# A change to a kernel

A Trainium2 kernel in Tile. Each change is traced through the code before it is run; then its result is given, and at the end why.

## The inputs

From the reference program:

~~~python
D_MODEL = 1024
BATCH = 1
SEQ = 1024
DEPTH = 2
DEC_BATCH = 8
DEC_SEQ = 1
PAST_LEN = 4096
PAGE_SIZE = 128
HEAD_DIM = 64
MIX_WIDTH = 384
N_GROUPS = MIX_WIDTH // HEAD_DIM
N_BRANCH = 4
CONV_WIDTH = 3
SWA_WINDOW = 128
SWA_Q_HEADS = 6
SWA_KV_HEADS = 2
SWA_REP = SWA_Q_HEADS // SWA_KV_HEADS
CHUNK = 128
DIL_GROUPS = ((128, 1), (512, 4), (2048, 16))
DIL_HEADS = N_GROUPS // len(DIL_GROUPS)
BLOCK = 128
ROPE_THETA = 10000.0
EPS = 1e-6
NEG_INF = -1e30
SPLIT_SIZES = (MIX_WIDTH, MIX_WIDTH, MIX_WIDTH, MIX_WIDTH,
               SWA_Q_HEADS * HEAD_DIM, SWA_KV_HEADS * HEAD_DIM, SWA_KV_HEADS * HEAD_DIM, MIX_WIDTH,
               MIX_WIDTH, MIX_WIDTH, MIX_WIDTH,
               MIX_WIDTH, MIX_WIDTH, MIX_WIDTH, MIX_WIDTH)
IN_COLS = sum(SPLIT_SIZES)
SPLIT_POINTS = tuple(int(s) for s in np.cumsum(SPLIT_SIZES)[:-1])
kernel_name = "hybrid_parallel_gated_mixers_step"
_drawn_inputs = setup_inputs
def setup_inputs(seed: int = 0) -> dict:
    key = jax.random.key(seed)
    ks = jax.random.split(key, 19)
    def nrm(k, shape, scale):
        return scale * jax.random.normal(k, shape, jnp.float32)
    n_swa = min(SWA_WINDOW, PAST_LEN)
    dil_rows = [min(w, PAST_LEN) for w, _ in DIL_GROUPS]
    return {
        "x_prompt": nrm(ks[0], (BATCH, SEQ, D_MODEL), 1.0),
        "x_sample": nrm(ks[1], (DEC_BATCH, DEC_SEQ, D_MODEL), 1.0),
        "state_conv": nrm(ks[2], (DEPTH, DEC_BATCH, CONV_WIDTH - 1, MIX_WIDTH), 0.5),
        "cache_swa_kv": nrm(ks[3], (DEPTH, DEC_BATCH, n_swa, 2, SWA_KV_HEADS, HEAD_DIM), 1.0),
        "cache_dil1_kv": nrm(ks[4], (DEPTH, DEC_BATCH, dil_rows[0], 2, DIL_HEADS, HEAD_DIM), 1.0),
        "cache_dil4_kv": nrm(ks[5], (DEPTH, DEC_BATCH, dil_rows[1], 2, DIL_HEADS, HEAD_DIM), 1.0),
        "cache_dil16_kv": nrm(ks[6], (DEPTH, DEC_BATCH, dil_rows[2], 2, DIL_HEADS, HEAD_DIM), 1.0),
        "norm_g": 1.0 + nrm(ks[7], (DEPTH, D_MODEL), 0.05),
        "w_in": nrm(ks[8], (DEPTH, D_MODEL, IN_COLS), D_MODEL ** -0.5),
        "conv_w": nrm(ks[9], (DEPTH, CONV_WIDTH, MIX_WIDTH), CONV_WIDTH ** -0.5),
        "attn_sinks": nrm(ks[10], (DEPTH, SWA_Q_HEADS), 1.0),
        "v_ln_g": 1.0 + nrm(ks[11], (DEPTH, MIX_WIDTH), 0.05),
        "v_ln_b": nrm(ks[12], (DEPTH, MIX_WIDTH), 0.02),
        "w_spatial": nrm(ks[13], (DEPTH, N_GROUPS, CHUNK, CHUNK), 0.5 * CHUNK ** -0.5),
        "b_spatial": 1.0 + nrm(ks[14], (DEPTH, N_GROUPS, CHUNK), 0.1),
        "w_branch": nrm(ks[15], (DEPTH, N_BRANCH, MIX_WIDTH, D_MODEL), MIX_WIDTH ** -0.5),
        "w_merge": nrm(ks[16], (DEPTH, D_MODEL, N_BRANCH * D_MODEL), D_MODEL ** -0.5),
        "w_out": nrm(ks[17], (DEPTH, D_MODEL, D_MODEL), D_MODEL ** -0.5),
        "final_norm_g": 1.0 + nrm(ks[18], (D_MODEL,), 0.05),
    }
def setup_inputs(seed=0):
    import zlib
    import numpy as np
    out = dict(_drawn_inputs(seed))
    spreads = {}
    factors = {'attn_sinks': 8.0, 'v_ln_b': 2.903}
    for name, (base, spread) in spreads.items():
        noise = np.random.default_rng([zlib.crc32(name.encode()), seed]).standard_normal(out[name].shape)
        drawn = base * np.exp(spread * noise) if base else spread * noise
        out[name] = __import__('jax').numpy.asarray(drawn.astype(out[name].dtype))
    for name, factor in factors.items():
        out[name] = (out[name] * factor).astype(out[name].dtype)
    return out
~~~

## The kernel

This version passes the check below. Parts that the changes do not touch are left out, as marked.

~~~python
from contextlib import ExitStack
import concourse.bass as bass
import concourse.tile as tile
from concourse import mybir
from concourse._compat import with_exitstack
F32 = mybir.dt.float32
F32R = mybir.dt.float32r
AF = mybir.ActivationFunctionType
ALU = mybir.AluOpType
AX = mybir.AxisListType
P = 128
DM = 1024
KT = 8
SEQ = 1024
NS = 8
T = SEQ + NS
CH = 344
NCH = 3
MIX = 384
IN_COLS = 5248
EPS = 1e-6
GROUPS = ((0, 3), (3, 6), (6, 8))
(A_B, A_C, A_H, A_G, S_Q, S_K, S_V, S_G, C_U, C_V, C_G, D_Q, D_K, D_V, D_G) = (
    0, 384, 768, 1152, 1536, 1920, 2048, 2176, 2560, 2944, 3328, 3712, 4096, 4480, 4864)
DIL = (1, 4, 16)
ROWS = (128, 512, 2048)
@with_exitstack
def kernel_body(ctx: ExitStack, tc: tile.TileContext, i, o, c):
    nc = tc.nc
    pe, act, dve, pool, sp = nc.tensor, nc.scalar, nc.vector, nc.gpsimd, nc.sync
    cp = ctx.enter_context(tc.tile_pool(name="cp", bufs=1))
    wp = ctx.enter_context(tc.tile_pool(name="wp", bufs=4))
    sl = ctx.enter_context(tc.tile_pool(name="sl", bufs=34))
    tp = ctx.enter_context(tc.tile_pool(name="tp", bufs=2))
    sm = ctx.enter_context(tc.tile_pool(name="sm", bufs=1))
    dr = ctx.enter_context(tc.tile_pool(name="dr", bufs=1, space=bass.MemoryType.DRAM))
    psA = ctx.enter_context(tc.tile_pool(name="psA", bufs=3, space=bass.MemoryType.PSUM))
    psS = ctx.enter_context(tc.tile_pool(name="psS", bufs=1, space=bass.MemoryType.PSUM))
    psM = ctx.enter_context(tc.tile_pool(name="psM", bufs=3, space=bass.MemoryType.PSUM))
    def slot(name, dt=F32):
        return sl.tile([P, T], dt, tag="slot", name=name)
    def claim(t):
        pool.memset(t[0:1], 0.0)
        return t
    def dec(shape, name):
        return sl.tile(shape, F32, tag="dec", name=name, bufs=3)
    def pacc():
        return psA.tile([P, 512], F32, tag="acc", name="acc")
    def pscore():
        return psS.tile([P, 2, 512], F32, tag="sc", name="sc")
    def pmisc():
        return psM.tile([P, 512], F32, tag="ms", name="ms")
    def ctmp(name):
        return tp.tile([P, CH], F32, tag="ct", name=name, bufs=4)
    def dscr(name, shape):
        return dr.tile(shape, F32, tag=name, name=name)
# ... lines 57 to 59 left out
    def mark(ins):
        marks.append(ins.ins)
        for x in [x for x in late if x[0] <= len(marks)]:
            late.remove(x)
            x[1]()
    def later(n, f):
        late.append((len(marks) + n, f))
    def store_later(n, dst, src):
        later(n, lambda: load(dst, src, 1))
    def load(dst, src, dist):
        d_ = sp.dma_start(dst, src)
        if len(marks) >= dist:
            tc.add_manual_dep(d_.ins, marks[-dist].name, nosync, reason="prefetch distance")
    ident = cp.tile([P, P], F32, name="ident")
    sp.dma_start(ident, c["ident"])
    band = cp.tile([P, 256], F32, name="band")
    blk2 = cp.tile([P, P], F32, name="blk2")
    onesm = cp.tile([P, P], F32, name="onesm")
    pool.memset(onesm, 1.0)
    halfsel = cp.tile([P, 2], F32, name="halfsel")
# ... lines 80 to 82 left out
    epst = cp.tile([P, 1], F32, name="epst")
    pool.memset(epst, EPS)
    gcol = cp.tile([P, 2, KT], F32, name="gcol")
    def blkcols(n):
        return slice(NS + P * n, NS + P * (n + 1))
    pieces = []
    def flat(ap):
        return ap.rearrange("r t h d -> (r t h d)")
    def flatcopy(dst, src, n):
        pieces.append((dst.rearrange("(q n) -> q n", q=16), src.rearrange("(q n) -> q n", q=16)))
# ... lines 93 to 110 left out
    def copy_piece():
        nload[0] += 1
        if pieces and nload[0] > 8:
            load(*pieces.pop(), 2)
    def split_w(shape, dmas):
        raw = wp.tile(list(shape), F32, tag="wr", name="wr", bufs=2)
        for sel, src in dmas:
            load(sel(raw), src, 4)
        hi = wp.tile(list(shape), F32R, tag="wh", name="wh", bufs=4)
        act.activation(hi, raw, AF.Copy)
        lo = wp.tile(list(shape), F32R, tag="wl", name="wl", bufs=4)
        pool.tensor_tensor(lo, raw, hi.bitcast(F32), op=ALU.subtract)
        return hi, lo
    def win_cols(l, c0, n):
        return i["w_in"][l, :, c0:c0 + n].rearrange("(k p) m -> p k m", p=P)
    def w_std(src, kt):
        r = split_w([P, kt, P], [(lambda t: t, src)])
        copy_piece()
        return r
    def w_pair(l, c0, j):
        r = split_w([P, KT, P], [
            (lambda t: t[:, :, 0:64], win_cols(l, c0 + 64 * j, 64)),
            (lambda t: t[:, :, 64:128], win_cols(l, c0 + 192 + 64 * j, 64))])
        copy_piece()
        return r
    def mm_cols(ps, w, kt, xh, xl, cs, first):
        hi, lo = w
        n = cs.stop - cs.start
        for k in range(kt):
            mm = pe.matmul(ps[:, :n], hi[:, k], xh[k][:, cs], start=(k == 0), stop=False)
            if k == 0 and first:
                mark(mm)
            pe.matmul(ps[:, :n], hi[:, k], xl[k][:, cs], start=False, stop=False)
            pe.matmul(ps[:, :n], lo[:, k], xh[k][:, cs], start=False, stop=(k == kt - 1))
    def mm_chunk(ps, w, kt, xh, xl, ch):
        mm_cols(ps, w, kt, xh, xl, slice(ch * CH, (ch + 1) * CH), kt == KT and ch == 0)
    between = []
    def fm_tile(w, kt, xh, xl, consumer):
        for ch in range(NCH):
            ps = pacc()
            mm_chunk(ps, w, kt, xh, xl, ch)
            consumer(ch, slice(ch * CH, (ch + 1) * CH), ps[:, :CH])
            if between:
                between.pop(0)()
    xres = [dscr(f"xres{l}", [KT, P, T]) for l in range(2)]
    def new_h(l):
        return [[slot(f"h{l}{a}_{k}", F32R) for k in range(KT)] for a in "hl"]
    def split_x(l, k, cs, x, h, on_dve=True):
        g, hi, lo = gcol[:, l, k:k + 1], h[0][k][:, cs], h[1][k][:, cs]
        act.activation(hi, x, AF.Identity, scale=g)
        if on_dve:
            dve.scalar_tensor_tensor(lo, x, g, hi.bitcast(F32), op0=ALU.mult, op1=ALU.subtract)
        else:
            w = x.shape[1]
            xg = tp.tile([P, 392], F32, tag="sq", name="xg", bufs=2)
            act.activation(xg[:, :w], x, AF.Identity, scale=g)
            pool.tensor_tensor(lo, xg[:, :w], hi.bitcast(F32), op=ALU.subtract)
    def square_acc(acc, x, first, eng):
        if first:
            act.activation(acc, x, AF.Square)
        else:
            w = x.shape[1]
            sq = tp.tile([P, 392], F32, tag="sq", name="sq", bufs=2)
            act.activation(sq[:, :w], x, AF.Square)
            eng.tensor_tensor(acc, acc, sq[:, :w], op=ALU.add)
    xin = []
    def load_x(n0, n1):
        for n in range(n0, n1):
            xb = slot(f"xin{n}") if n < 5 else dec([P, T], f"xin{n}")
            sp.dma_start(xb[:, :DM], i["x_prompt"][0, n * P:(n + 1) * P, :])
            xin.append(xb)
# ... lines 182 to 193 left out
    fcol = cp.tile([P, KT], F32, name="fcol")
# ... lines 195 to 216 left out
    sq0 = sm.tile([P, 9], F32, tag="sq0", name="sq0")
# ... lines 218 to 221 left out
    for l in range(2):
        def rope_products(ws, qs):
            for ch in range(NCH):
                for w, q in zip(ws, qs):
                    ps = pacc()
                    mm_chunk(ps, w, KT, hh, hl, ch)
                    act.activation(q[:, ch * CH:(ch + 1) * CH], ps[:, :CH], AF.Copy)
            return qs
        def rope(q, out=None):
            qs = slot("qs")
            for a in range(4):
# ... lines 233 to 235 left out
            pool.tensor_tensor(qs, qs, sinT, op=ALU.mult)
            if out is None:
                dve.tensor_tensor(q, q, qs, op=ALU.add)
                return q
# ... lines 240 to 244 left out
        def rope_tile(w, name):
            return rope(rope_products([w], [slot(name)])[0])
# ... lines 247 to 252 left out
        rr, rtok = slot("rr"), sm.tile([P, 9], F32, tag="rtok", name="rtok", bufs=2)
# ... lines 254 to 263 left out
        for n0, n1 in ((8, 9), (0, 4), (4, 8)):
            ps = pmisc()
            M = NS if n0 == 8 else P
            for n in range(n0, n1):
                dg = sm.tile([P, P], F32, tag="dg", name="dg", bufs=2)
                dve.tensor_scalar(dg[:M, :M], ident[:M, :M], rtok[:M, n:n + 1], None, op0=ALU.mult)
                pe.matmul(ps[:, (n - n0) * P:(n - n0) * P + M], onesm[:M], dg[:M, :M], start=True, stop=True)
            cs = slice(0, NS) if n0 == 8 else slice(NS + n0 * P, NS + n1 * P)
# ... lines 272 to 275 left out
        cw = sm.tile([P, 3, 3], F32, tag="cw", name="cw")
        for t in range(3):
            load(cw[:, :, t], i["conv_w"][l, t].rearrange("(j p) -> p j", p=P), 2)
        nsink = sm.tile([P, 3, 2], F32, tag="nsink", name="nsink")
        sink6 = sm.tile([P, 6], F32, tag="sink6", name="sink6")
        load(sink6, i["attn_sinks"][l].partition_broadcast(P), 2)
        dve.tensor_scalar(nsink, sink6.rearrange("p (h j) -> p j h", h=2), -1.0, None, op0=ALU.mult)
        ws0 = sm.tile([P, 3], F32, tag="ws0", name="ws0")
        bview = i["b_spatial"][l].rearrange("(j h) t -> h j t", h=2)
# ... lines 285 to 287 left out
        def tm_group(srcs, kk, consumer):
            N = sum(n for _, n in srcs)
            ws = []
            for k0 in range(0, KT, kk):
                dmas = []
                c0 = 0
                for col, n in srcs:
                    src = i["w_in"][l, k0 * P:(k0 + kk) * P, col:col + n].rearrange("(k p) m -> p k m", p=P)
                    dmas.append((lambda t, c0=c0, n=n: t[:, :, c0:c0 + n], src))
                    c0 += n
                ws.append(split_w([P, kk, N], dmas))
                copy_piece()
            for n in list(range(8)) + [8]:
                cols = blkcols(n) if n < 8 else slice(0, NS)
                M = P if n < 8 else NS
# ... lines 303 to 315 left out
        def tm_v(srcs, off):
            vn = [sl.tile([P, 4, 256], F32, tag="slot", name=f"vn{off}{q}") for q in range(2)]
            def vdst(n):
                return vn[n // 4][:, n % 4] if n < 8 else vsam[:, off:off + 256]
            def ev(n, M, ps):
                act.activation(vdst(n), ps, AF.Identity, scale=rtok[:M, n:n + 1])
                if n < 8:
                    act.dma_start(vscr[n * P:(n + 1) * P, off:off + 256], vdst(n))
# ... lines 324 to 338 left out
        cvt = [sl.tile([P, 2, MIX], F32, tag="slot", name=f"cv{q}") for q in range(4)]
        lnst = sm.tile([P, 9, 6], F32, tag="lnst", name="lnst")
        lnmv = sm.tile([P, 9, 2], F32, tag="lnmv", name="lnmv")
        dve.memset(lnmv, 1.0)
        def cdst(n):
            return cvt[n // 2][:, n % 2] if n < 8 else cvs
        def ev_c(n, M, ps):
            act.activation(cdst(n), ps, AF.Identity, scale=rtok[:M, n:n + 1])
            dve.bn_stats(lnst[:M, n], cdst(n))
            dve.bn_aggr(lnmv[:M, n], lnst[:M, n])
# ... lines 349 to 351 left out
        def load_v(a):
            t = dec([P, 8, P], f"v{a}")
            src = vscr[:, a * P:(a + 1) * P]
            if a < 2:
                load(t, src.rearrange("(n i) c -> i n c", i=P), 2)
            elif a == 2:
                v = src.rearrange("(b i r) c -> b i r c", b=2, i=P, r=4)
                tv = t.rearrange("p (r b) c -> p r b c", b=2)
                for b in range(2):
                    load(tv[:, :, b], v[b], 2)
            else:
                load(t, src.rearrange("(t u) c -> t u c", u=8), 2)
            return t
# ... lines 365 to 372 left out
        for n in range(9):
            M = P if n < 8 else NS
            if n == 0:
                lnr = sm.tile([P, 9], F32, tag="lnr", name="lnr")
# ... lines 377 to 408 left out
        def cache_k(kt, nm, d=1):
            dst = o[nm][l, 0, :, 0].rearrange("t h d -> t (h d)")
            nb = dst.shape[0] // P
            if d == 1:
                blks = list(range(8 - nb, 8))
                dsts = [dst[n * P:(n + 1) * P, :] for n in range(nb)]
            elif d == 4:
                blks = [2 * r + 1 for r in range(4)]
                dv = dst.rearrange("(i r) c -> r i c", r=4)
                dsts = [dv[r] for r in range(4)]
            else:
                blks = list(range(8))
                dv = dst.rearrange("(i u) c -> u i c", u=8)
                dsts = [dv[u] for u in range(8)]
            kx = sl.tile([P, 8, P], F32, tag="slot", name="kx")
            for n0 in range(0, nb, 4):
                m = min(4, nb - n0)
                ps = pmisc()
                for n in range(m):
                    pe.transpose(ps[:, n * P:(n + 1) * P], kt[:, blkcols(blks[n0 + n])], ident)
                act.activation(kx[:, n0:n0 + m], ps[:, :m * P].rearrange("p (n c) -> p n c", c=P), AF.Copy)
            for n in range(nb):
                act.dma_start(dsts[n], kx[:, n])
            ps = pmisc()
            pe.transpose(ps[:NS, :P], kt[:, 0:NS], ident)
            kr = sm.tile([NS, P], F32, tag="kr", name="kr", bufs=2)
            act.activation(kr, ps[:NS, :P], AF.Copy)
            dst = o[nm.replace("_p", "_s")]
            dst = dst[l, :, dst.shape[2] - 1, 0].rearrange("b h d -> b (h d)")
            act.dma_start(dst, kr)
        class Unit:
            def __init__(self, qs, ks, nk, mask, vs, mx, den, soft, out):
                self.qs, self.ks, self.nk, self.mask, self.vs = qs, ks, nk, mask, vs
                self.mx, self.den, self.soft, self.out = mx, den, soft, out
        def attend(units):
            pinned = [False]
            def pin(ins):
                if pinned[0]:
                    tc.keep_in_program_order(ins)
                pinned[0] = True
            def scores(pair):
                ps = pscore()
                for a, u in enumerate(pair):
                    for h in range(2):
                        pin(pe.matmul(ps[:, h, a * 256:a * 256 + u.nk], u.qs[h], u.ks[h], start=True, stop=True))
                return ps
            def soften(pair, ps):
                for a, u in enumerate(pair):
                    u.s = tp.tile([P, 2, 256], F32, tag="s", name="s", bufs=2)
                    for h in range(2):
                        dve.tensor_tensor_reduce(u.s[:, h, :u.nk], ps[:, h, a * 256:a * 256 + u.nk], u.mask,
                                                 scale=0.125, scalar=-3e38, op0=ALU.add, op1=ALU.max,
                                                 accum_out=u.mx[:, h:h + 1])
                    u.soft(u)
            def transposed(pair):
                for u in reversed(pair):
                    kb = u.nk // P
                    ps = pmisc()
                    for h in (1, 0):
                        for b in range(kb):
                            pin(pe.transpose(ps[:, (h * kb + b) * P:(h * kb + b + 1) * P],
                                             u.s[:, h, b * P:(b + 1) * P], ident))
                    u.pt = tp.tile([P, 512], F32, tag="pt", name="pt")
                    act.activation(u.pt[:, :2 * u.nk], ps[:, :2 * u.nk], AF.Copy)
            def results(pair):
                po = pmisc()
                for a, u in enumerate(pair):
                    kb = u.nk // P
                    for b in range(kb):
                        for h in range(2):
                            pin(pe.matmul(po[h * 64:(h + 1) * 64, a * P:(a + 1) * P], u.vs[b][h],
                                          u.pt[:, (h * kb + b) * P:(h * kb + b + 1) * P],
                                          start=(b == 0), stop=(b == kb - 1)))
                for a, u in enumerate(pair):
                    act.activation(u.out, po[:, a * P:(a + 1) * P], AF.Copy)
            pairs = [units[n:n + 2] for n in range(0, len(units), 2)]
            ps = scores(pairs[0])
            for n, pair in enumerate(pairs):
                soften(pair, ps)
# ... lines 488 to 491 left out
                if n + 1 < len(pairs):
                    ps = scores(pairs[n + 1])
            pinned[0] = False
            results(pairs[-1])
        def exps(u, negm):
            for h in range(2):
                act.activation(u.s[:, h, :u.nk], u.s[:, h, :u.nk], AF.Exp, bias=negm[:, h:h + 1],
                               accum_out=u.den[:, h:h + 1])
        def halves(t, sel):
            return [t[h * 64:(h + 1) * 64][sel] for h in range(2)]
        cache_k(kB, "swa_p")
        qBs = []
        for j in range(4):
            t = sm.tile([P, NS], F32, tag=f"qbs{j}", name=f"qbs{j}")
            dve.tensor_copy(t, (qB + [kB])[j][:, 0:NS])
            qBs.append(t)
        OB = [slot(f"OB{j}") for j in range(3)]
        for t in OB:
            claim(t[:, 0:1])
        vB = load_v(0)
        stB = sm.tile([P, 8, 3, 4], F32, tag="stB", name="stB")
        units = []
        for n in range(8):
            nk = 256 if n else P
            mask = band if n else band[:, P:256]
            kcols = slice(NS + P * (n - 1), NS + P * (n + 1)) if n else blkcols(0)
            ks = halves(kB, (slice(None), kcols))
            kbs = (n - 1, n) if n else (n,)
            vs = [[vB[:, b, h * 64:(h + 1) * 64] for h in range(2)] for b in kbs]
            for j in range(3):
                def soft(u, j=j):
                    negm = u.mx
                    dve.scalar_tensor_tensor(negm, u.mx, -1.0, nsink[:, j], op0=ALU.mult, op1=ALU.min)
                    exps(u, negm)
                    es = sm.tile([P, 2], F32, tag="es", name="es", bufs=4)
                    dve.tensor_tensor(es, negm, nsink[:, j], op=ALU.subtract)
                    act.activation(es, es, AF.Exp)
                    dve.tensor_tensor(es, es, u.den, op=ALU.add)
                    dve.reciprocal(es, es)
                    for h in range(2):
                        dve.tensor_scalar(u.s[:, h, :u.nk], u.s[:, h, :u.nk], es[:, h:h + 1], None, op0=ALU.mult)
                st = stB[:, n, j]
                units.append(Unit(halves(qB[j], (slice(None), blkcols(n))), ks, nk, mask, vs, st[:, 0:2], st[:, 2:4],
                                  soft, OB[j][:, blkcols(n)]))
        attend(units)
        class Decode:
            def __init__(self, kind):
                self.kind, self.isB = kind, kind == "B"
                self.sd = sm.tile([P, 3, 2, NS], F32, tag="sd" + kind, name="sd")
                self.new = sm.tile([NS, 3, 2], F32, tag="new" + kind, name="new")
                self.qscr = dscr(f"qscr{kind}{l}", [3, NS, P])
            def load_c(self, j, part):
                nm = "cache_swa_kv" if self.isB else f"cache_dil{DIL[j]}_kv"
                d = 1 if self.isB else DIL[j]
                t = dec([P, NS, P], f"c{self.kind}{part}")
                src = i[nm][l].rearrange("b (r q) t h d -> r q t b (h d)", q=d)[:, 0, part]
                load(t, src, 2)
                return t
            def scores(self, j, q, k):
                if j == 0 or not self.isB:
                    self.kc = self.load_c(j, 0)
                ps = pmisc()
                pe.transpose(ps[:NS, :P], q, ident)
                qr = sm.tile([NS, P], F32, tag="kr", name="qr", bufs=2)
                dve.tensor_copy(qr, ps[:NS, :P])
                sp.dma_start(self.qscr[j], qr)
                qb = dec([P, NS, P], "qb")
                sp.dma_start(qb, self.qscr[j].rearrange("b c -> (b c)").partition_broadcast(P))
                pool.tensor_tensor(qb, qb, self.kc, op=ALU.mult)
                dve.tensor_reduce(self.sd[:, j].rearrange("p h b -> p b h"),
                                  qb.rearrange("p b (h d) -> p b h d", h=2), axis=AX.X, op=ALU.add)
                qk = sm.tile([P, NS], F32, tag="qk", name="qk")
                dve.tensor_tensor(qk, q, k, op=ALU.mult)
                pe.matmul(ps[:NS, P:P + 2], qk, halfsel, start=True, stop=True)
                dve.tensor_scalar(self.new[:, j], ps[:NS, P:P + 2], 0.125, None, op0=ALU.mult)
            def finish(self, O):
                return decode_finish(self, O)
        def decode_finish(D, O):
            isB, sd = D.isB, D.sd
            sx = sl.tile([NS, 3, 2, P + 1], F32, tag="slot", name="sx")
            dve.tensor_copy(sx[:, :, :, P], D.new)
            for h in range(2):
                ps = pmisc()
                for j in range(3):
                    pe.transpose(ps[:NS, j * P:(j + 1) * P], sd[:, j, h], ident)
                dve.tensor_scalar(sx[:, :, h, 0:P], ps[:NS, :3 * P].rearrange("p (j k) -> p j k", j=3), 0.125, None,
                                  op0=ALU.mult)
            m = sm.tile([NS, 3, 2], F32, tag="dm", name="dm")
            den = sm.tile([NS, 3, 2], F32, tag="dden", name="dden")
            wt = sm.tile([NS, 3, 2], F32, tag="dw", name="dw")
            dve.tensor_reduce(m, sx, axis=AX.X, op=ALU.max)
            if isB:
                dve.scalar_tensor_tensor(m, m, -1.0, nsink[:NS], op0=ALU.mult, op1=ALU.min)
                dve.tensor_scalar(m, m, -1.0, None, op0=ALU.mult)
            dve.tensor_tensor(sx, sx, m.unsqueeze(3).to_broadcast([NS, 3, 2, P + 1]), op=ALU.subtract)
            act.activation(sx, sx, AF.Exp)
            dve.tensor_reduce(den, sx, axis=AX.X, op=ALU.add)
            if isB:
                dve.tensor_tensor(wt, m, nsink[:NS], op=ALU.add)
                act.activation(wt, wt, AF.Exp, scale=-1.0)
                dve.tensor_tensor(den, den, wt, op=ALU.add)
                dve.reciprocal(wt, den)
            else:
                mm = sm.tile([NS, 2], F32, tag="dmm", name="dmm")
                dve.tensor_tensor(mm, m[:, 0], m[:, 1], op=ALU.max)
                dve.tensor_tensor(mm, mm, m[:, 2], op=ALU.max)
                dve.tensor_tensor(m, m, mm.unsqueeze(1).to_broadcast([NS, 3, 2]), op=ALU.subtract)
                act.activation(wt, m, AF.Exp)
                dve.tensor_tensor(den, den, wt, op=ALU.mult)
                dve.tensor_tensor(mm, den[:, 0], den[:, 1], op=ALU.add)
                dve.tensor_tensor(mm, mm, den[:, 2], op=ALU.add)
                dve.reciprocal(mm, mm)
                dve.tensor_tensor(wt, wt, mm.unsqueeze(1).to_broadcast([NS, 3, 2]), op=ALU.mult)
            dve.tensor_tensor(sx, sx, wt.unsqueeze(3).to_broadcast([NS, 3, 2, P + 1]), op=ALU.mult)
            ps = pmisc()
            for j in range(3):
                for h in range(2):
                    pe.transpose(ps[:, (j * 2 + h) * NS:(j * 2 + h + 1) * NS], sx[:, j, h, 0:P], ident[:NS, :NS])
            pd = sm.tile([P, 3, 2, NS], F32, tag="pd", name="pd")
            dve.tensor_copy(pd.rearrange("p j h b -> p (j h b)"), ps[:, :48])
            pn = sm.tile([NS, 3, 2, NS], F32, tag="pn", name="pn")
            dve.tensor_tensor(pn.rearrange("p j h b -> p (j h) b"), sx.rearrange("p j h k -> p (j h) k")[:, :, P].unsqueeze(2).to_broadcast([NS, 6, NS]),
                              ident[:NS, :NS].unsqueeze(1).to_broadcast([NS, 6, NS]), op=ALU.mult)
            vc = [D.load_c(j, 1) for j in range(1 if isB else 3)]
            def values(j0):
                js = range(3) if isB else range(j0, j0 + 1)
                po = pmisc()
                pov = po[:, :len(js) * NS].rearrange("p (j b) -> p j b", b=NS)
                def part(h):
                    hs = slice(h * 64, (h + 1) * 64)
                    pnj, pdj = pn[:, js.start:js.stop, h], pd[:, js.start:js.stop, h]
                    vo = h * 64 if isB else P + P * j0 + h * 64
                    pe.matmul(pov[hs], vsam[:, vo:vo + 64], pnj, start=True, stop=False)
                    for b in range(NS):
                        pe.matmul(pov[hs, :, b], vc[j0][:, b, hs], pdj[:, :, b], start=False, stop=(b == NS - 1))
                    if h:
                        for j in js:
                            dve.tensor_copy(O[j][:, 0:NS], pov[:, j - j0])
                between.extend([lambda: part(0), lambda: part(1)])
            return values
        def ev_silu(y):
            def f(ch, cs, ps):
                g, t = ctmp("g"), ctmp("th")
                dve.tensor_tensor(g, ps, rr[:, cs], op=ALU.mult)
                act.activation(t, g, AF.Tanh, scale=0.5)
                dve.scalar_tensor_tensor(t, t, 1.0, g, op0=ALU.add, op1=ALU.mult)
                pool.tensor_tensor(y[:, cs], y[:, cs], t, op=ALU.mult)
            return f
        def ev_mul(y):
            def f(ch, cs, ps):
                dve.tensor_tensor(y[:, cs], y[:, cs], ps, op=ALU.mult)
            return f
        yscr = [dscr(f"yscr{l}_{n}", [3, P, T]) for n in range(3)]
        for j in range(3):
            fm_tile(w_std(win_cols(l, C_U + P * j, P), KT), KT, hh, hl, ev_mul(yC[j]))
            fm_tile(w_std(win_cols(l, C_G + P * j, P), KT), KT, hh, hl, ev_silu(yC[j]))
            store_later(1, yscr[2][j], yC[j])
        yA = [None] * 3
        def conv_a(j, rows):
            y, z = slot(f"yA{j}"), slot("z")
            yA[j] = y
            def ev_copy(ch, cs, ps, z=z):
                dve.tensor_tensor(z[:, cs], ps, rr[:, cs], op=ALU.mult)
            fm_tile(w_std(win_cols(l, A_C + P * j, P), KT), KT, hh, hl, ev_copy)
            rows()
            pool.tensor_tensor(z, z, rr, op=ALU.mult)
            fm_tile(w_std(win_cols(l, A_H + P * j, P), KT), KT, hh, hl, ev_mul(z))
            stt = sm.tile([16, P], F32, tag="kr", name="stt", bufs=2)
            load(stt, i["state_conv"][l, :, :, j * P:(j + 1) * P].rearrange("b r c -> (b r) c"), 2)
            ps = pmisc()
            pe.transpose(ps[:, 0:16], stt, ident[:16, :16])
            pe.transpose(ps[:NS, P:2 * P], z[:, 0:NS], ident)
            pe.transpose(ps[:2, 2 * P:3 * P], z[:, T - 2:T], ident)
            s2 = sm.tile([P, NS, 2], F32, tag="s2", name="s2")
            dve.tensor_copy(s2.rearrange("p b r -> p (b r)"), ps[:, 0:16])
            zos = sm.tile([NS, P], F32, tag="kr", name="zos", bufs=2)
            act.activation(zos, ps[:NS, P:2 * P], AF.Copy)
            act.dma_start(o["conv_s"][l, :, 1, j * P:(j + 1) * P], zos)
            zop = sm.tile([2, P], F32, tag="kr", name="zop", bufs=2)
            act.activation(zop, ps[:2, 2 * P:3 * P], AF.Copy)
            act.dma_start(o["conv_p"][l, 0, :, j * P:(j + 1) * P], zop)
            dve.tensor_scalar(y, z, cw[:, j, 2:3], None, op0=ALU.mult)
            for t, d in ((1, 1), (0, 2)):
                dve.scalar_tensor_tensor(y[:, NS + d:T], z[:, NS:T - d], cw[:, j, t:t + 1], y[:, NS + d:T],
                                         op0=ALU.mult, op1=ALU.add)
                dve.scalar_tensor_tensor(y[:, 0:NS], s2[:, :, t], cw[:, j, t:t + 1], y[:, 0:NS],
                                         op0=ALU.mult, op1=ALU.add)
            pool.tensor_tensor(y, y, rr, op=ALU.mult)
        def gate_a(j):
            in_a(j)
            out_a(j)
        def in_a(j):
            fm_tile(w_std(win_cols(l, A_B + P * j, P), KT), KT, hh, hl, ev_mul(yA[j]))
        def out_a(j):
            y = yA[j]
            fm_tile(w_std(win_cols(l, A_G + P * j, P), KT), KT, hh, hl, ev_silu(y))
            store_later(1, yscr[0][j], y)
        OD = []
        dqs, dks = [], []
        sscr = dscr(f"sscr{l}", [SEQ, 12])
        def branch_d(g):
            dk, dq = slot(f"dk{g}"), slot(f"dq{g}")
            claim(dk[:, 0:1])
            claim(dq[:, 0:1])
            d = (1, 4, 8)[g]
            rope_products([w_std(win_cols(l, D_K + P * g, P), KT)], [dk])
            dk = rope(dk, (slot("dkp"), d) if g else None)
            rope_products([w_std(win_cols(l, D_Q + P * g, P), KT)], [dq])
            dq = rope(dq, (slot("dqp"), d) if g else None)
            for nm, src, lst in (("dqs", dq, dqs), ("dks", dk, dks)):
                t = sm.tile([P, NS], F32, tag=f"{nm}{g}", name=f"{nm}{g}")
                dve.tensor_copy(t, src[:, 0:NS])
                lst.append(t)
            vg = load_v(1 + g)
            og = slot(f"OD{g}")
            claim(og[:, 0:1])
            OD.append(og)
            std = sm.tile([P, 8, 4], F32, tag="std", name="std")
            units = []
            def soft(u):
                negm = sm.tile([P, 2], F32, tag="es", name="negm", bufs=4)
                dve.tensor_scalar(negm, u.mx, -1.0, None, op0=ALU.mult)
                exps(u, negm)
            for u in range(8):
                if g == 0:
                    n = u
                    nk = 256 if n else P
                    mask = band if n else band[:, P:256]
                    kc = slice(NS + P * (n - 1), NS + P * (n + 1)) if n else blkcols(0)
                    qv = [t[:, blkcols(n)] for t in halves(dq, slice(None))]
                    kv_ = [t[:, kc] for t in halves(dk, slice(None))]
                    kbs = (n - 1, n) if n else (n,)
                    vs = [[vg[:, b, h * 64:(h + 1) * 64] for h in range(2)] for b in kbs]
                    oview = og[:, blkcols(n)]
                elif g == 1:
                    r, b = u // 2, u % 2
                    nk = 256 if b else P
                    mask = band if b else band[:, P:256]
                    qv = [t[:, blkcols(2 * r + b)] for t in halves(dq, slice(None))]
                    kv_ = [t[:, NS + 2 * r * P:NS + 2 * r * P + nk] for t in halves(dk, slice(None))]
                    vs = [[vg[:, r * 2 + b_, h * 64:(h + 1) * 64] for h in range(2)] for b_ in range(b + 1)]
                    oview = og[:, NS:].rearrange("p (i r) -> p r i", r=4)[:, r, b * P:(b + 1) * P]
                else:
                    nk = P
                    mask = blk2
                    qv = [t[:, blkcols(u)] for t in halves(dq, slice(None))]
                    kv_ = [t[:, blkcols(u)] for t in halves(dk, slice(None))]
                    vs = [[vg[:, u, h * 64:(h + 1) * 64] for h in range(2)]]
                    oview = og[:, NS:].rearrange("p (i u) -> p u i", u=8)[:, u]
                units.append(Unit(qv, kv_, nk, mask, vs, std[:, u, 0:2], std[:, u, 2:4], soft, oview))
            attend(units)
            if g == 0:
                act.dma_start(sscr.rearrange("(n i) c -> i n c", i=P)[:, :, 0:4], std)
            elif g == 1:
                sv = sscr.rearrange("(b i r) c -> r i b c", b=2, i=P, r=4)
                for r in range(4):
                    act.dma_start(sv[r][:, :, 4:8], std[:, 2 * r:2 * r + 2])
            else:
                act.dma_start(sscr.rearrange("(t u) c -> t u c", u=8)[:, :, 8:12], std)
            return lambda: cache_k(dk, f"dil_p{g}", d)
        def gate_d(j):
            sg = slot(f"sg{j}")
            fm_tile(w_std(win_cols(l, D_G + P * j, P), KT), KT, hh, hl, ev_gate(sg))
            return sg
        def ev_gate(sg):
            def f(ch, cs, ps):
                g, t = ctmp("g"), ctmp("th")
                dve.tensor_tensor(g, ps, rr[:, cs], op=ALU.mult)
                act.activation(t, g, AF.Tanh, scale=0.5)
                dve.scalar_tensor_tensor(sg[:, cs], t, 1.0, g, op0=ALU.add, op1=ALU.mult)
            return f
        decD = Decode("D")
        conv_a(0, branch_d(0))
        in_a(0)
        conv_a(1, lambda: None)
        decD.scores(0, dqs[0], dks[0])
        decB = Decode("B")
        for j in range(3):
            decB.scores(j, qBs[j], qBs[3])
        decB.finish(OB)(0)
        out_a(0)
        for j in range(3):
            fm_tile(w_pair(l, S_G, j), KT, hh, hl, ev_silu(OB[j]))
            store_later(1, yscr[1][j], OB[j])
        rows = branch_d(1)
        in_a(1)
        rows()
        decD.scores(1, dqs[1], dks[1])
        out_a(1)
        conv_a(2, branch_d(2))
        decD.scores(2, dqs[2], dks[2])
        sg0 = gate_d(0)
        values_d = decD.finish(OD)
        al = sm.tile([P, 8, 3, 4], F32, tag="al", name="al", bufs=1)
        sp.dma_start(al.rearrange("p n g c -> p n (g c)"), sscr.rearrange("(n i) c -> i n c", i=P))
        mx = sm.tile([P, 8, 2], F32, tag="mx", name="mx", bufs=1)
        ew = sm.tile([P, 8, 3, 2], F32, tag="ew", name="ew", bufs=1)
        dw = sm.tile([P, 8, 3, 2], F32, tag="dwp", name="dwp", bufs=1)
        dve.tensor_tensor(mx, al[:, :, 0, 0:2], al[:, :, 1, 0:2], op=ALU.max)
        dve.tensor_tensor(mx, mx, al[:, :, 2, 0:2], op=ALU.max)
        dve.tensor_tensor(ew, al[:, :, :, 0:2], mx.unsqueeze(2).to_broadcast([P, 8, 3, 2]), op=ALU.subtract)
        act.activation(ew, ew, AF.Exp)
        dve.tensor_tensor(dw, ew, al[:, :, :, 2:4], op=ALU.mult)
        dve.tensor_tensor(mx, dw[:, :, 0], dw[:, :, 1], op=ALU.add)
        dve.tensor_tensor(mx, mx, dw[:, :, 2], op=ALU.add)
        dve.reciprocal(mx, mx)
        dve.tensor_tensor(ew, ew, mx.unsqueeze(2).to_broadcast([P, 8, 3, 2]), op=ALU.mult)
        ps = pmisc()
        pe.transpose(ps[:48, :P], ew.rearrange("p n g e -> p (n g e)"), ident)
        ewt = sm.tile([48, P], F32, tag="kr", name="ewt", bufs=2)
        dve.tensor_copy(ewt, ps[:48, :P])
        ascr = dscr(f"ascr{l}", [48, P])
        sp.dma_start(ascr, ewt)
        av = ascr.rearrange("(n g e) i -> g e n i", n=8, g=3, e=2)
        for g in range(3):
            at = sl.tile([P, 8, P], F32, tag="slot", name="at")
            claim(at[:, 0, 0:1])
            for e in range(2):
                sp.dma_start(at[e * 64:(e + 1) * 64], av[g, e].partition_broadcast(64))
            dve.tensor_tensor(OD[g][:, NS:], OD[g][:, NS:], at.rearrange("p n i -> p (n i)"), op=ALU.mult)
        gate_a(2)
        def load_y(n):
            r = [dec([P, T], f"y{n}{j}") for j in range(3)]
            for j in range(3):
                load(r[j], yscr[n][j], 1)
            return r
        ynext = load_y(2)
        for j in range(3):
            values_d(j)
        sgs = [sg0, gate_d(1), gate_d(2)]
        yD = [dec([P, T], f"yD{j}") for j in range(3)]
        for j in range(3):
            pool.tensor_tensor(yD[j], OD[j], sgs[j], op=ALU.mult)
        mg = [None] * KT
        mh, ml = [None] * KT, [None] * KT
        def split_m(m, ch):
            cs = slice(ch * CH, (ch + 1) * CH)
            act.activation(mh[m][:, cs], mg[m][:, cs], AF.Copy)
            dve.tensor_tensor(ml[m][:, cs], mg[m][:, cs], mh[m].bitcast(F32)[:, cs], op=ALU.subtract)
        order = (2, 3, 1, 0)
        for bi, n in enumerate(order):
            yh, yl = [], []
            yy = ynext
            for j in range(3):
                t = yy[j]
                th, tl = slot(f"yh{n}{j}", F32R), slot(f"yl{n}{j}", F32R)
                act.activation(th, t, AF.Copy)
                dve.tensor_tensor(tl, t, th.bitcast(F32), op=ALU.subtract)
                yh.append(th)
                yl.append(tl)
            for m in range(KT):
                ms = slice(m * P, (m + 1) * P)
                if n == 1:
                    wv = i["w_branch"][l, n, :, ms].rearrange("(h j p) m -> h p j m", h=2, p=64)
                    wpj = split_w([P, 3, P], [(lambda t: t[0:64], wv[0]), (lambda t: t[64:128], wv[1])])
                else:
                    wpj = split_w([P, 3, P], [(lambda t: t,
                                               i["w_branch"][l, n, :, ms].rearrange("(j p) m -> p j m", p=P))])
                wg = w_std(i["w_merge"][l, :, n * DM + m * P:n * DM + (m + 1) * P].rearrange("(k p) m -> p k m", p=P), KT)
                if bi == 0:
                    mg[m] = slot(f"mg{m}")
                if bi == 0 and m == 0:
                    ynext = yD
                if m == 4 and bi in (1, 2):
                    ynext = load_y(order[bi + 1])
                for ch in range(NCH):
                    cs = slice(ch * CH, (ch + 1) * CH)
                    pg = pacc()
                    mm_chunk(pg, wg, KT, hh, hl, ch)
                    pp = pacc()
                    mm_chunk(pp, wpj, 3, yh, yl, ch)
                    t = ctmp("th")
                    dve.tensor_tensor(t, pg[:, :CH], rr[:, cs], op=ALU.mult)
                    act.activation(t, t, AF.Tanh, scale=0.5)
                    if bi == 0:
                        dve.scalar_tensor_tensor(mg[m][:, cs], t, 1.0, pp[:, :CH], op0=ALU.add, op1=ALU.mult)
                    else:
                        dve.scalar_tensor_tensor(t, t, 1.0, pp[:, :CH], op0=ALU.add, op1=ALU.mult)
                        pool.tensor_tensor(mg[m][:, cs], mg[m][:, cs], t, op=ALU.add)
        for m in range(KT):
            mh[m], ml[m] = slot(f"mh{m}", F32R), slot(f"ml{m}", F32R)
        for ch in range(NCH):
            for m in range(KT):
                split_m(m, ch)
        NTAIL = 3
        ssq = slot("ssq1")
        if l == 0:
            nh = new_h(1)
        else:
            xT = [slot(f"xT{k}") for k in range(KT)]
        def final_block(n, last):
            M = P if n < 8 else NS
            cols = blkcols(n) if n < 8 else slice(0, NS)
            pr = pmisc()
            pe.matmul(pr[:M, 0:1], ssq[:, cols], onesm[:, 0:1], start=True, stop=False)
            pe.matmul(pr[:M, 0:1], last, onesm[:, 0:1], start=False, stop=True)
            rt = sm.tile([P, 1], F32, tag="rt", name="rt", bufs=3)
            act.activation(rt[:M], pr[:M, 0:1], AF.Sqrt, bias=epst[:M], scale=1.0 / DM)
            dve.reciprocal(rt[:M], rt[:M])
            yt = slot("yt")
            dst = o["y_prompt"][0, n * P:(n + 1) * P, :] if n < 8 else o["y_sample"].rearrange("b s d -> (b s) d")
            for k0 in (0, 4):
                fs = slice(k0 * P, (k0 + 4) * P)
                ps = pmisc()
                for k in range(4):
                    pe.transpose(ps[:M, k * P:(k + 1) * P], xT[k0 + k][:, cols], ident)
                if k0:
                    act.activation(yt[:M, fs], ps[:M, :], AF.Identity, scale=rt[:M])
                else:
                    dve.tensor_scalar(yt[:M, fs], ps[:M, :], rt[:M], None, op0=ALU.mult)
                sp.dma_start(dst[:, fs], yt[:M, fs])
        def wout(m):
            return w_std(i["w_out"][l, :, m * P:(m + 1) * P].rearrange("(k p) m -> p k m", p=P), KT)
        def wout_chunk(m, w, cs, first=False):
            n = cs.stop - cs.start
            xr = tp.tile([P, 392], F32, tag="xr", name="xr", bufs=3)[:, :n]
            load(xr, xres[l][m, :, cs], 2)
            ps = pacc()
            mm_cols(ps, w, KT, mh, ml, cs, first)
            dve.scalar_tensor_tensor(xr, ps[:, :n], 0.25, xr, op0=ALU.mult, op1=ALU.add)
            if l == 0:
                split_x(1, m, cs, xr, nh)
                act.dma_start(xres[1][m, :, cs], xr)
                square_acc(ssq[:, cs], xr, m == 0, pool)
            else:
                act.activation(xT[m][:, cs], xr, AF.Identity, scale=fcol[:, m:m + 1])
                if m == KT - 1:
                    sq = tp.tile([P, 392], F32, tag="sq", name="sq", bufs=2)
                    act.activation(sq[:, :n], xr, AF.Square)
                    return sq
                square_acc(ssq[:, cs], xr, m == 0, dve)
        for m in range(KT - NTAIL):
            w = wout(m)
            for ch in range(NCH):
                wout_chunk(m, w, slice(ch * CH, (ch + 1) * CH), ch == 0)
        wt_ = [wout(m) for m in range(KT - NTAIL, KT)]
        ready = []
        for n0, n1 in GROUPS:
            c0 = NS + n0 * P if n0 else 0
            cs = slice(c0, NS + n1 * P)
            for m in range(KT - NTAIL, KT):
                sq = wout_chunk(m, wt_[m - KT + NTAIL], cs, n0 == 0)
                while ready:
                    final_block(*ready.pop(0))
            if l == 1:
                for n in list(range(n0, n1)) + ([] if n0 else [8]):
                    ready.append((n, sq[:, (slice(NS + n * P - c0, NS + (n + 1) * P - c0) if n < 8 else slice(0, NS))]))
        for r in ready:
            final_block(*r)
        if l == 0:
            hh, hl = nh
    while pieces:
        d_, s_ = pieces.pop()
        sp.dma_start(d_, s_)
_INS = ["x_prompt", "x_sample", "state_conv", "cache_swa_kv", "cache_dil1_kv", "cache_dil4_kv", "cache_dil16_kv",
        "norm_g", "w_in", "conv_w", "attn_sinks", "v_ln_g", "v_ln_b", "w_spatial", "b_spatial", "w_branch", "w_merge",
        "w_out", "final_norm_g"]
_OUTS = [("y_prompt", (1, 1024, 1024)), ("y_sample", (8, 1, 1024)),
         ("conv_p", (2, 1, 2, 384)), ("conv_s", (2, 8, 2, 384)),
         ("swa_p", (2, 1, 128, 2, 2, 64)), ("swa_s", (2, 8, 128, 2, 2, 64)),
         ("dil_p0", (2, 1, 128, 2, 2, 64)), ("dil_s0", (2, 8, 128, 2, 2, 64)),
         ("dil_p1", (2, 1, 512, 2, 2, 64)), ("dil_s1", (2, 8, 512, 2, 2, 64)),
         ("dil_p2", (2, 1, 1024, 2, 2, 64)), ("dil_s2", (2, 8, 2048, 2, 2, 64)),
         ("chunk_v_s", (2, 8, 1, 384))]
def _constants():
    import numpy as np
    f = np.float32
    pos = np.concatenate([np.full(NS, 4096), np.arange(SEQ)]).astype(f)
    inv = f(10000.0) ** (-np.arange(32, dtype=f) / f(32))
    ang = (pos[None, :] * inv[:, None]).astype(f)
    cos, sin = np.cos(ang).astype(f), np.sin(ang).astype(f)
    q, k = np.arange(P)[:, None], np.arange(2 * P)[None, :]
    dist = q - k + P
    band = np.where((dist >= 0) & (dist <= P), f(0), f(-8e30)).astype(f)
    kk = np.arange(P)[None, :]
    blk2 = np.where(((q - kk) % 2 == 0) & (kk <= q), f(0), f(-8e30)).astype(f)
    return {"ident": np.eye(P, dtype=f), "band": band, "blk2": blk2,
            "cos": np.concatenate([cos, cos, cos, cos], 0), "sin": np.concatenate([-sin, sin, -sin, sin], 0)}
def kernel(**inputs):
# ... lines 971 to 975 left out
    for name in _INS:
        a = np.ascontiguousarray(inputs[name])
        arrays[f"in_{name}_dram"] = a
        ins[name] = nc.dram_tensor(f"in_{name}_dram", a.shape, mybir.dt.from_np(a.dtype), kind="ExternalInput").ap()
    for name, a in _constants().items():
        arrays[f"const_{name}_dram"] = a
        cons[name] = nc.dram_tensor(f"const_{name}_dram", a.shape, F32, kind="ExternalInput").ap()
    for k, (name, shape) in enumerate(_OUTS):
        outs[name] = nc.dram_tensor(f"out_{k}_dram", shape, F32, kind="ExternalOutput").ap()
# ... lines 985 to 989 left out
~~~

## The check

Each version is built for the chip and then run in the instruction-level simulator with its race detector on. The run must end, and the outputs must be finite and agree with the reference within bounds. A version can fail by a data race, a semaphore race, a deadlock, NaN or inf, wrong values, a read of memory that it has not written, or a refusal by the build. The simulator fills memory that was never written with NaN and refuses most reads of bytes that still belong to an earlier tile. Tile gives a tile its slot at its first write; tiles of one tag take their slots in the order in which the code first writes them, while other ready work may be reordered; a deadlock over slots is found when the kernel is built. The race detector takes semaphore waits and drains, with what follows from them, as order. Queue order serves between TensorE's matmuls and transposes, except in the row-tile case below; on another engine it does not order a compute instruction's write after an earlier compute instruction's read, whatever the distance. It also counts as data races, when nothing orders them, two engines on one PSUM bank and 32-partition quadrant, reads included; two matmuls from different row tiles of one tiling mode into one bank and quadrant; and two Pool instructions in which different Q7 cores both read or both write the same 16 partitions, the cores being counted from each operand's start partition. A wait on an engine's compute instruction covers its earlier compute instructions. Most reads of SBUF or PSUM bytes last written under another tensor's name are refused, padding included.

## Change 1, to the kernel above

~~~diff
--- before.py
+++ after.py
@@ -647,13 +647,14 @@
             fm_tile(w_std(win_cols(l, C_G + P * j, P), KT), KT, hh, hl, ev_silu(yC[j]))
             store_later(1, yscr[2][j], yC[j])
         yA = [None] * 3
-        def conv_a(j, rows):
+        def conv_a(j, rows=None):
             y, z = slot(f"yA{j}"), slot("z")
             yA[j] = y
             def ev_copy(ch, cs, ps, z=z):
                 dve.tensor_tensor(z[:, cs], ps, rr[:, cs], op=ALU.mult)
             fm_tile(w_std(win_cols(l, A_C + P * j, P), KT), KT, hh, hl, ev_copy)
-            rows()
+            if rows:
+                rows()
             pool.tensor_tensor(z, z, rr, op=ALU.mult)
             fm_tile(w_std(win_cols(l, A_H + P * j, P), KT), KT, hh, hl, ev_mul(z))
             stt = sm.tile([16, P], F32, tag="kr", name="stt", bufs=2)
@@ -677,9 +678,6 @@
                 dve.scalar_tensor_tensor(y[:, 0:NS], s2[:, :, t], cw[:, j, t:t + 1], y[:, 0:NS],
                                          op0=ALU.mult, op1=ALU.add)
             pool.tensor_tensor(y, y, rr, op=ALU.mult)
-        def gate_a(j):
-            in_a(j)
-            out_a(j)
         def in_a(j):
             fm_tile(w_std(win_cols(l, A_B + P * j, P), KT), KT, hh, hl, ev_mul(yA[j]))
         def out_a(j):
@@ -702,6 +700,8 @@
                 t = sm.tile([P, NS], F32, tag=f"{nm}{g}", name=f"{nm}{g}")
                 dve.tensor_copy(t, src[:, 0:NS])
                 lst.append(t)
+            return (lambda: cache_k(dk, f"dil_p{g}", d)), (lambda: attend_d(g, dk, dq))
+        def attend_d(g, dk, dq):
             vg = load_v(1 + g)
             og = slot(f"OD{g}")
             claim(og[:, 0:1])
@@ -748,7 +748,6 @@
                     act.dma_start(sv[r][:, :, 4:8], std[:, 2 * r:2 * r + 2])
             else:
                 act.dma_start(sscr.rearrange("(t u) c -> t u c", u=8)[:, :, 8:12], std)
-            return lambda: cache_k(dk, f"dil_p{g}", d)
         def gate_d(j):
             sg = slot(f"sg{j}")
             fm_tile(w_std(win_cols(l, D_G + P * j, P), KT), KT, hh, hl, ev_gate(sg))
@@ -761,10 +760,12 @@
                 dve.scalar_tensor_tensor(sg[:, cs], t, 1.0, g, op0=ALU.add, op1=ALU.mult)
             return f
         decD = Decode("D")
-        conv_a(0, branch_d(0))
+        rows, attention = branch_d(0)
+        conv_a(0, rows)
+        decD.scores(0, dqs[0], dks[0])
+        attention()
         in_a(0)
-        conv_a(1, lambda: None)
-        decD.scores(0, dqs[0], dks[0])
+        conv_a(1)
         decB = Decode("B")
         for j in range(3):
             decB.scores(j, qBs[j], qBs[3])
@@ -773,14 +774,19 @@
         for j in range(3):
             fm_tile(w_pair(l, S_G, j), KT, hh, hl, ev_silu(OB[j]))
             store_later(1, yscr[1][j], OB[j])
-        rows = branch_d(1)
+        rows, attention = branch_d(1)
         in_a(1)
         rows()
         decD.scores(1, dqs[1], dks[1])
+        attention()
         out_a(1)
-        conv_a(2, branch_d(2))
+        conv_a(2)
+        rows, attention = branch_d(2)
+        sg0 = gate_d(0)
+        rows()
         decD.scores(2, dqs[2], dks[2])
-        sg0 = gate_d(0)
+        attention()
+        in_a(2)
         values_d = decD.finish(OD)
         al = sm.tile([P, 8, 3, 4], F32, tag="al", name="al", bufs=1)
         sp.dma_start(al.rearrange("p n g c -> p n (g c)"), sscr.rearrange("(n i) c -> i n c", i=P))
@@ -809,7 +815,7 @@
             for e in range(2):
                 sp.dma_start(at[e * 64:(e + 1) * 64], av[g, e].partition_broadcast(64))
             dve.tensor_tensor(OD[g][:, NS:], OD[g][:, NS:], at.rearrange("p n i -> p (n i)"), op=ALU.mult)
-        gate_a(2)
+        out_a(2)
         def load_y(n):
             r = [dec([P, T], f"y{n}{j}") for j in range(3)]
             for j in range(3):
~~~

### Trace

1. The diff, hunk by hunk.
 - Hunk 1: `conv_a` takes `rows=None` and calls it only if given. No buffer changes.
 - Hunk 2: `gate_a` goes; its halves `in_a` and `out_a` stay.
 - Hunk 3: `branch_d` ends after the `dqs`/`dks` copies and returns two lambdas. The rest becomes `attend_d(g, dk, dq)`, touching `vg` (tag dec, 3 bufs), `og` (slot, 34), `std` (1 buf), PSUM tags sc and ms, and `sscr`.
 - Hunk 4: the old return goes.
 - Hunks 5 and 6: the call order changes. For each g, `decD.scores(g)` and the cache rows come before the attention; `in_a(2)` comes before `decD.finish`; `gate_d(0)` comes between `branch_d(2)` and its rows.
 - Hunk 7: `gate_a(2)` becomes `out_a(2)`.

2. Names and closures. Does `attend_d` use a name that stayed behind? `d` appears only in `cache_k(dk, f"dil_p{g}", d)`, which is now built in `branch_d`, where `d = (1, 4, 8)[g]` is local. `dk` is rebound by `dk = rope(dk, ...)` before the lambdas are made, and each call of `branch_d` has its own cells, so rebinding `rows, attention` does not mix groups. `attend_d` is defined before its first call. `gate_a` has one printed caller, and hunk 7 replaces it. `conv_a(1)` and `conv_a(2)` pass no rows: group 1 calls `rows()` itself after `in_a(1)`, group 2 after `gate_d(0)`, and group 0 passes them to `conv_a(0)`. All three `dil_p*` outputs are still written once per layer.

3. Does each moved read still follow its writer? `decD.scores(0, dqs[0], dks[0])` now runs before the attention. It reads `dqs[0]` and `dks[0]`, appended and written by `dve.tensor_copy(t, src[:, 0:NS])` inside `branch_d(0)`, and for g = 1, 2 likewise. `OD.append(og)` moved into the attention. The first user of `OD` is `decD.finish(OD)`, after all three `attention()` calls, so the list holds three tiles in order 0, 1, 2. The `sscr` read into `al` comes after all three stores of `std`, in code order, so Tile sees writes then read.

4. The dec tag, 3 slots, in the order of first writes, layer by layer. New order around g = 0: kc (D0), qb, vg0; then B: kcB, qb, qb, qb, and vc0 in `decB.finish`. Three slots hold kc, qb and vg0 at once. kcB needs kc or qb back; the last readers of both are `pool.tensor_tensor(qb, qb, self.kc ...)` and the `tensor_reduce`, which depend on none of the later tiles. During B, kcB stays over three `scores` calls while the other slots turn over qb. For g = 1: kc, qb, vg1. For g = 2: kc, qb, vg2, then three vc.

5. Could vc and y2 tiles lock? vc0 to vc2 wait for kc, qb and vg2. vg2 is last read by `results` in the third attention, which needs none of the vc tiles. The three tiles of `load_y(2)` wait for vc, which the six `between` parts read; those run in `gate_d(1)` and `gate_d(2)`, 3 chunks each, six pops. Those gates need weights (tags wr, wh, wl) and slot tiles, not y2. The y2 loads wait on the sync engine; the matter is whether weight loads later in the code can go ahead, and they are ready work of another tag, which the scheduler may move. The neighbourhood `out_a`, `load_y(2)`, `values_d`, gates has not been altered by the diff either. No cycle appears.

6. `between` and `in_a(2)`. Could moving `in_a(2)` make it take a part too early or too late? B's two parts are queued by `decB.finish(OB)(0)` and popped in the first two chunks of `out_a(0)`. When `in_a(2)` runs, the list is empty; D's parts are queued only by `values_d(j)`. So `pool.tensor_tensor(yD[j], OD[j], sgs[j], ...)` finds columns 0:8 of `OD[j]` written by the parts, as six pops have happened.

7. Slot tag, 34. At `conv_a(0)` the printed tiles are 16 of h, rr, 3 of OB, dk0, dq0, z, kx and yA0, then og0: about 26 with an in-flight qs. The longer life is of dk0 and dq0 over `conv_a(0)`. At group 2: 16 + rr + OD0 + OD1 + yA2 + dk, dq, dkp, dqp, qs + sg0 + kx: 28 at most, then og2 once some are freed. If a few left-out tables take slots too, there is still room, and any wait would be on a reader that does not depend on the waiting tile: kx's readers are transposed copies going out by DMA, qs's reader is the rope sum.

8. yA2. `in_a(2)` multiplies `yA[2]`, last written by `pool.tensor_tensor(y, y, rr, ...)` in `conv_a(2)`, which comes first. `out_a(2)` then multiplies by silu and calls `store_later(1, yscr[0][2], y)`, fired at the next marked matmul, that of `gate_d(1)`. `load_y(0)` reads it two branches on. The order of contents is conv, times B, times gate, as before.

9. Small tags. `kr` (2 bufs): in `conv_a(0)` it goes kr of `cache_k`, stt, zos, zop, and then qr. Each is freed by its own transpose or DMA. `qk` and `std` have 1 buf: std of g = 1 waits for the `sscr` DMA of g = 0. `es` (4) turns inside each soft. None is held across a wait for its own successor.

10. PSUM. `decD.scores` takes one ms bank, written by a transpose and by `pe.matmul(ps[:NS, P:P + 2], qk, halfsel, ...)`, and read by DVE between and after. It is freed before the attention needs a third ms bank, or the attention waits; the halfsel matmul needs only qk, from `dqs` and `dks`, so it does not depend on the attention. Is the pinned order a danger? Part of `attend` is left out (the lines between `soften` and the next `scores`) and is not guessed at; it was not edited, and the pinned instructions follow the decode's PE work in code order. In the attention's score matmuls, h = 0 and h = 1 start at partitions 0 and 64, two row tiles, but write `ps[:, h, ...]`, a bank each of the sc tile. The PSUM page of the Trainium skill makes two engines on one bank and quadrant an error; here each new neighbour has its own tile, and within a tile Tile serializes any same-bank pair of two engines.

11. Pool neighbours. `claim(og[:, 0:1])` is a memset of partition 0 and now follows `pool.tensor_tensor(qb, qb, self.kc, ...)`. Both start at partition 0, so core 0 serves partitions 0 to 15 in each; the GPSIMD page's hazard concerns partitions written by a different core, which is not the case. The other new Pool neighbours (rope's qs product, y times rr and the weight splits among them) also start at 0.

12. DRAM. `qscr` of each Decode has a row per j, written then read in `scores`; `cache_k` writes outputs from dk, which the attention only reads afterwards. Two readers of dk do not conflict, and no writer of dk follows until the slot is released.

13. Weighing. No fault was found. The riskiest new access is the dec sequence kc, qb, vg ahead of the attention, and it is closed by kc and qb being released by `pool.tensor_tensor(qb, qb, self.kc, ...)` and its reduce, neither of which needs the attention. Some doubt stays over slot pressure in unseen lines. The forecast is that the version passes.

Verdict before the run: it passes the check (chance of passing: 88 in 100).

### Result

The version passed the check. It also gave the right result on a Trainium2 chip.

## Why change 1 passed

A near version deadlocked:

~~~text
DeadlockException: Deadlock detected!
Tile v3_5524 (needed by I-5525, InstDMACopy from kernel.py::70) is waiting for a slot of tag 'dec' of pool 'sl' (bufs=3); all of that tag's slots are held by cD1_5518, cD1_5520, cD1_5522.
Tile pt_5580 (needed by I-5581, InstActivation from kernel.py::472) is waiting for a slot of tag 'pt' (without tag= or offset=, a tile's tag is its name) of pool 'tp' (bufs=2); all of that tag's slots are held by pt_5551, pt_5556.
[cut]
~~~

From that version to this one:

~~~diff
--- before.py
+++ after.py
@@ -786,7 +786,7 @@
         rows()
         decD.scores(2, dqs[2], dks[2])
-        values_d = decD.finish(OD)
         attention()
         in_a(2)
+        values_d = decD.finish(OD)
         al = sm.tile([P, 8, 3, 4], F32, tag="al", name="al", bufs=1)
         sp.dma_start(al.rearrange("p n g c -> p n (g c)"), sscr.rearrange("(n i) c -> i n c", i=P))
~~~

The easiest place to break is tag `dec`, with `bufs=3`. `decD.finish` loads three value caches, `vc = [D.load_c(j, 1) for j in range(1 if isB else 3)]`. It emits none of their readers: these are the closures of `values`, emitted only when `values_d(j)` has queued them in `between` and `gate_d(1)` and `gate_d(2)` pop them. So from `finish` until those gates all three slots are taken.

The third attention also needs one, `vg = load_v(1 + g)`. Here `attention()` stands before `values_d = decD.finish(OD)`, so `vg` comes first, and its last readers, the matmuls of `results`, need no `vc`.

The near version calls `finish` first. Its message shows the result: `v3` (g = 2) waits for `dec`, held by three `cD1` tiles. The matmuls reading `pt` need `v3`, so both `pt` slots stay held and the third `pt` waits. The `vc` readers likely cannot go ahead: their `ms` tiles come after the attention's in code order. The rule is first writes of one tag in code order, stated with the check; the message shows the holders. The kernel before the change was protected because `branch_d(2)` ran its attention inside the call, before `finish`.

The trace in hindsight. The forecast was right. Steps 4 and 5 decided it: order kc, qb, `vg2`, then three `vc`, with `vg2` released by `results`, "which needs none of the vc tiles".

Step 5 is false in "has not been altered by the diff either": the diff replaces `gate_a(2)` by `out_a(2)` there. Step 2 is false in "`d` appears only in": the two `rope` calls that stay in `branch_d` use `d` too, which does no harm. Step 7 counts loosely: "about 26 with an in-flight qs" lists 26 tiles without qs, 27 with it; "28 at most" lists 27 (16 + rr + two OD + yA2 + five + sg0 + kx).

Step 5's weight loads that "the scheduler may move" was a guess; step 7's left-out tables and step 10's `attend` were unseen. The pass settles that these bring no build deadlock.

To carry over. When calls that share a slot tag are reordered and one fills all its slots with tiles whose readers are emitted later through queued closures, check that nothing those readers must follow needs a tile of that tag first written between the fill and them. The `load_y(2)` tiles are first written there too, and only wait, since no `vc` reader needs them.
